# A change to a kernel

A Trainium2 kernel in raw Bass. Each change is traced through the code before it is run; then its result is given, and at the end why.

## The inputs

From the reference program:

~~~python
D_MODEL = 1024
BATCH = 1
SEQ = 512
DEPTH = 1
CHUNK = 64
N_PREV_CHUNKS = 8
BAND_CHUNKS = N_PREV_CHUNKS + 1
N_HEADS = 16
HEAD_DIM = 64
D_ATTN = N_HEADS * HEAD_DIM
D_CONV = D_MODEL
CONV_WIDTH = 3
MAX_REL = 256
D_FF = 4 * D_MODEL
N_BRANCHES = 2
EPS = 1e-6
NEG_INF = -1e30
DEPTH_2 = 2
F32 = jnp.float32
N_MIXERS = 4
GRID_W = 64
MEM_LEN = 256
NORM_EPS = 1e-6
ATT_HEADS = 16
ATT_KV_HEADS = 4
ATT_HEAD_DIM = D_MODEL // ATT_HEADS
ATT_Q_W = ATT_HEADS * ATT_HEAD_DIM
ATT_KV_W = ATT_KV_HEADS * ATT_HEAD_DIM
ROPE_THETA = 10000.0
WINDOW = 128
ATT_BLOCK = 128
NA_ROWS_MAX = 8
NA_COLS = 16
NA_QCOLS = 16
NA_KCOLS = NA_QCOLS + NA_COLS
X_HEADS = 4
X_HEAD_DIM = 128
X_W = X_HEADS * X_HEAD_DIM
HG_KEY_DIM = 128
HG_HEADS = D_MODEL // HG_KEY_DIM
HG_VAL_DIM = D_MODEL // HG_HEADS
HG_W = HG_HEADS * HG_KEY_DIM
HG_CHUNK = 16
SSM_INNER = 2 * D_MODEL
SSM_HEAD_DIM = 64
SSM_HEADS = SSM_INNER // SSM_HEAD_DIM
SSM_GROUPS = 8
SSM_HEADS_PER_GROUP = SSM_HEADS // SSM_GROUPS
def setup_inputs(seed=0):
    out = dict(first_inputs(seed))
    for name, value in second_inputs(seed + 1).items():
        if name != "x":
            out[name + "_2"] = value
    return out
def setup_inputs(seed=0):
    import zlib
    import numpy as np
    out = dict(_drawn_inputs(seed))
    spreads = {}
    factors = {'q_norm_g': 8.0,
     'k_norm_g': 8.0,
     'conv_b': 4.901,
     'b_gate': 8.0,
     'mem_norm_g_2': 4.602,
     'a_sink_2': 8.0,
     'b_lb_logits_2': 60.632,
     'ffn_conv_b_2': 4.283,
     'b_norm_g_2': 8.0}
    for name, (base, spread) in spreads.items():
        noise = np.random.default_rng([zlib.crc32(name.encode()), seed]).standard_normal(out[name].shape)
        drawn = base * np.exp(spread * noise) if base else spread * noise
        out[name] = jnp.asarray(drawn.astype(out[name].dtype))
    for name, factor in factors.items():
        out[name] = (out[name] * factor).astype(out[name].dtype)
    return out
~~~

## The kernel

This version passes the check below. Parts that the changes do not touch are left out, as marked.

~~~python
import itertools
from contextlib import ExitStack
import numpy as np
import concourse.bass as bass
from concourse import mybir
F32 = mybir.dt.float32
F32R = mybir.dt.float32r
ALU = mybir.AluOpType
ACT = mybir.ActivationFunctionType
P = 128
T = 512
D = 1024
DT = D // P
BLOCKS = T // P
EPS = 1e-6
NEG = -1e30
# ... lines 17 to 19 left out
BANKS = 4
HEADS, HEAD_DIM, CHUNK, MAX_REL = 16, 64, 64, 256
# ... lines 22 to 24 left out
P_BUFS = 2 * (LOOK + 1)
# ... lines 26 to 28 left out
X_HEADS = 4
FF2 = 2816 // P
HG_HEADS, HG_CHUNK = 8, 16
CHUNKS = T // HG_CHUNK
BLOCK_CHUNKS = P // HG_CHUNK
TOKENS = ["q0", "q1", "k0", "k1", "v0", "v1"]
WIDE = {"ffn_in0": (4, 5, 6), "ffn_in1": (4, 5, 6), "b_in": (6, 5), "b_out": (4,)}
# ... lines 36 to 59 left out
CONST_W = _at
MASK_COLS = {}
_at = 0
for _name, _n in [(f"{d}{level}", P if level == 0 else P // 2) for d in "fb" for level in range(4)]:
# ... lines 64 to 69 stand in the diff
        self.first_slot, self.first_cb, self.prev = first_slot, first_cb, prev
        self.slots = cbs * kt // SLOT_TILES
        self.lead = name in LEAD
        self.free = None
# ... lines 74 to 79 left out
def place_accumulators(stages, names):
    last, turn = {}, 0
    for name in names:
        st = stages[name]
        st.banks, st.before = [], []
        for c in range(st.cbs):
            extra = BANKS <= c < BANKS + len(WIDE.get(name, ()))
            bank = WIDE[name][c - BANKS] if extra else turn % BANKS
            turn += not extra
            st.banks.append(bank)
            st.before.append(None if extra else last.get(bank))
            if not extra:
                last[bank] = (st, c)
class Order:
    def __init__(self, eng, own):
        self.eng, self.own, self.count, self.last = eng, own, {}, None
    def wait(self):
        if self.last is not None:
            self.eng.wait_ge(*self.last)
    def __call__(self, ins, sem=None):
        sem = self.own if sem is None else sem
# ... lines 101 to 106 left out
class Joined:
    def __init__(self, first, tiles, second):
        self.first, self.tiles, self.second = first, tiles, second
    def __getitem__(self, index):
        _, k, cols = index
        return self.first[:, k, cols] if k < self.tiles else self.second[:, k - self.tiles, cols]
class Unit:
    def __init__(self, q, k, width, bias, scale, sink, v, out_part, out_cols, last, dst, heads_bias=None):
        self.q, self.k, self.width, self.bias, self.scale, self.sink = q, k, width, bias, scale, sink
        self.v, self.out_part, self.out_cols, self.last, self.dst = v, out_part, out_cols, last, dst
        self.heads_bias = heads_bias
def build(nc, stream, x_in, mem_in, consts_in, rope_in, params_in, masks_in, ext_in, out):
# ... lines 119 to 128 left out
    with ExitStack() as ctx:
        def sem(name):
            return ctx.enter_context(nc.semaphore(name))
        KB = 1024
        base = (nc.sbuf_base + 63) // 64 * 64
        def sb(name, shape, offset, dtype=F32):
            return nc.alloc_sbuf_tensor_at(name, [P] + list(shape), dtype, offset=base + offset)
        w_raw = sb("w_raw", [RING, D], 0)
        w_lo = sb("w_lo", [RING, SLOT_TILES, P], 0, F32R)
        w_hi = sb("w_hi", [RING, SLOT_TILES, P], 24 * KB, F32R)
        x_res = sb("x_res", [DT, T], 48 * KB)
        h_hi = sb("h_hi", [DT, T], 64 * KB, F32R)
# ... lines 141 to 148 stand in the diff
        for name, n in [("zero", 1), ("k_g8", 1), ("half_gate_b", 16), ("lower", 16), ("one_less", 16), ("less_one", 16), ("eps_d", 1), ("eps_q", 1),
                        ("eps_v", 1), ("neg_sink", 16), ("neg_max", P_BUFS), ("row_sum", P_BUFS), ("sink_exp", P_BUFS), ("inv_sum", P_BUFS),
                        ("rms_tok", BLOCKS), ("rstd_tok", BLOCKS), ("eps_tok", BLOCKS),
                        ("head_sums", 16), ("head_root", 16), ("head_inv", 16), ("decay_f", CHUNKS), ("decay_b", CHUNKS),
                        ("block_f", BLOCKS), ("block_b", BLOCKS),
                        ("lb_exp", 32), ("root_warm", 1)]:
            small[name] = sb(name, [n], at)
            at += -(-4 * n // 32) * 32
        at = (at + 63) // 64 * 64
        rope = sb("rope", [2, T], at)
        ffn_tmp = sb("ffn_tmp", [2, T], at)
        at += 4 * KB
        rstd_in = sb("rstd_in", [T], at)
        at += 2 * KB
        arena = at
        assert base + arena + 96 * KB <= nc.sbuf_usable_end, (base + arena + 96 * KB, nc.sbuf_usable_end)
        def ar(name, shape, kb, dtype=F32):
            return sb(name, shape, arena + int(kb * KB), dtype)
# ... lines 167 to 189 left out
        up_hi, up_lo = Joined(x0_hi, 1, h_hi[:, 1:, :]), Joined(x0_lo, 1, h_lo[:, 1:, :])
        mem = ar("mem", [DT, MEM], 80)
        mem_k = [ar(f"mem_k{i}", [X_HEADS, MEM], 80 + 8 * i) for i in range(2)]
        mem_v = [ar(f"mem_v{i}", [MEM // P, X_HEADS * P], 84 + 8 * i) for i in range(2)]
# ... lines 194 to 200 stand in the diff
        xq = ar("xq", [X_HEADS, T], 48)
        probs2 = ar("probs2", [P_BUFS, T], 56)
        probs2_t = ar("probs2_t", [2, T], 68)
        y_all = sb("y_all", [DT, T], 64 * KB)
        hid_hi = ar("hid_hi", [FF2, T], 0, F32R)
        hid_lo = ar("hid_lo", [FF2, T], 44, F32R)
        hid_tmp = ar("hid_tmp", [FF2, T], 44)
# ... lines 208 to 221 stand in the diff
        end_f, end_b = ar("end_f", [3 * CHUNKS + 2], 93.5), ar("end_b", [3 * CHUNKS + 2], 95.5)
        def const(name, n=P):
            c = CONST_COLS[name]
            return consts[:, c:c + n]
# ... lines 226 to 229 left out
        ps_s = [ctx.enter_context(nc.psum_tensor(f"ps_s{i}", [P, T], F32)) for i in range(2)]
        ps_t = ctx.enter_context(nc.psum_tensor("ps_t", [P, T], F32))
        ps_o = ctx.enter_context(nc.psum_tensor("ps_o", [P, T], F32))
# ... lines 233 to 312 left out
        hg_k = [sem(f"hg_k{d}") for d in range(2)]
        hg_st = sem("hg_st")
        hg_ket = sem("hg_ket")
        hg_s = sem("hg_s")
# ... lines 317 to 342 left out
        for layer in range(2):
            for h in range(X_HEADS):
                for t in range(BLOCKS):
                    units_x[layer].append(Unit(
# ... lines 347 to 349 left out
                        dst=o2[:, h + (0 if layer else DT), :]))
# ... lines 351 to 377 left out
        def _(sp):
            sp.dma_start(w_raw[:, 0, :], stream[0]).then_inc(loaded[0], 16)
            for i, part in enumerate(map(slice, X_CUTS[:-1], X_CUTS[1:])):
                sp.dma_start(x_res[:, part, :], x_in[:, part, :]).then_inc(x_loaded[i], 16)
# ... lines 382 to 385 left out
            sp.dma_start(masks_f32[:], masks_in).then_inc(masks_loaded, 16)
# ... lines 387 to 396 left out
        def _(pool):
            def split(slot):
# ... lines 399 to 405 left out
                else:
                    hi_done, first = hi_made, 2 * (slot - len(ACT_SLOTS) * (slot > ACT_SLOTS[0]))
                    for half in (slice(0, D // 2), slice(D // 2, D)):
                        nc.gpsimd.tensor_copy(hi[:, half], raw[:, half]).then_inc(hi_made, 1)
# ... lines 410 to 425 left out
        def _(pe):
# ... lines 427 to 437 left out
            def three_passes(st, ps, s, t, x_hi, x_lo, k, cols, done=1):
# ... lines 439 to 441 left out
                mm = nc.tensor.matmul(ps, lo, x_hi[:, k, 0:cols], start=False, stop=(k == st.kt - 1))
                if t == SLOT_TILES - 1 and done:
                    mm.then_inc(slot_done, done)
# ... lines 445 to 534 left out
            def transpose_v(st, c, src, blocks=BLOCKS):
# ... lines 536 to 538 left out
                for b in range(blocks):
                    mm = nc.tensor.transpose(ps_t[:, b * P:(b + 1) * P], src[:, b * P:(b + 1) * P], const("ident"))
                mm.then_inc(vt_done, 1)
            def scores(units, j):
# ... lines 543 to 548 left out
                for b in range(blocks):
                    cols = slice(b * P, (b + 1) * P)
                    for i, u in enumerate(pair):
                        mm = nc.tensor.matmul(ps_s[i][:, cols], u.q, u.k[:, cols], start=True, stop=True)
                        if b == blocks - 1:
                            mm.then_inc(s_ready, 1)
            def attention(units, p, p_t, also, begun=0):
                u0 = n["unit"]
                def turn(i):
# ... lines 558 to 560 left out
                    src = p[:, (u0 + i) % P_BUFS, :]
                    for b in range(u.width // P):
                        mm = nc.tensor.transpose(ps_t[:, b * P:(b + 1) * P], src[:, b * P:(b + 1) * P], const("ident"))
                    mm.then_inc(pt_made, 1)
                def weigh(j):
# ... lines 566 to 572 left out
                    for b, i in order if rows < P else sorted(order, key=lambda at: at[1]):
                        u = pair[i]
                        mm = nc.tensor.matmul(ps_o[u.out_part:u.out_part + rows, u.out_cols[0]:u.out_cols[1]], u.v[b],
                                              p_t[:, (u0 + 2 * j + i) % 2, b * P:(b + 1) * P],
                                              start=(b == 0), stop=(b == blocks - 1))
                        if b == blocks - 1:
                            mm.then_inc(pv_done, 1)
# ... lines 580 to 595 left out
            def tokens(g, x_hi, x_lo, ready, then):
                st = stages[TOKENS[g]]
                for s in range(st.slots):
                    slot = st.first_slot + s
                    pe.wait_ge(split_made, slot + 1)
                    for b in range(BLOCKS):
# ... lines 602 to 604 left out
                        for half in range(2):
# ... lines 606 to 613 left out
                            mm = nc.tensor.matmul(out_, x_hi[:, k, cols], lo, start=False, stop=(k == st.kt - 1))
                        if b == BLOCKS - 1:
                            mm.then_inc(slot_done, 1)
                        elif s == st.slots - 1:
                            mm.then_inc(tok_made, 1)
                        then(s * BLOCKS + b)
            def first_sums(at):
# ... lines 621 to 624 left out
                if at == 13:
                    take_t(rms_tok_made, 1)
                    pe.wait_ge(rms_ready, 1)
                    for b in range(BLOCKS):
                        mm = nc.tensor.transpose(ps_t[:, b * P:(b + 1) * P], rms[:, b * P:(b + 1) * P], const("ident"))
                    mm.then_inc(rms_turned, 1)
            def turn_tokens(g, at):
                if at in (2, 4, 6, 8):
# ... lines 633 to 636 left out
                    for c in range(BANKS):
                        cols = slice(c * P, (c + 1) * P)
                        mm = nc.tensor.transpose(ps_t[:, cols], qk_tok[:, i % 2, cols], const("ident"))
                    mm.then_inc(qk_turned, 1)
# ... lines 641 to 661 left out
            for half in range(2):
                looped(stages[f"up{half}"], 4, up_hi, up_lo, ready=waits_for(h_ready, n["h"]), then=early_norm)
                looped(stages[f"down{half}"], 4, u_hi, u_lo, ready=waits_for(u_ready, half * HALF))
            n["h"] += DT
            def square_sums(src, last):
                for b in range(BLOCKS):
                    mm = nc.tensor.matmul(ps_t[:, b:b + 1], src[:, b * P:(b + 1) * P], const("ones")[:, 0:1],
# ... lines 669 to 674 left out
            def last_block(st, x_hi, x_lo, sq, then):
# ... lines 676 to 692 left out
                for b in range(BLOCKS):
                    mm = nc.tensor.matmul(ps_o[:, b * P:(b + 1) * P], rstd[:, b:b + 1].to_broadcast([P, P]), const("ident"),
                                          start=True, stop=True)
                mm.then_inc(y_rstd, 1)
# ... lines 697 to 767 left out
            def head_in(h, j):
                if h < HG_HEADS:
                    first = (X_HEADS + 5 * h) * DT
# ... lines 771 to 774 left out
            def out_lead(k, done=1):
                pe.wait_ge(o_ready, DT + 12 + k + 1)
                lead_step(stages["b_out"], k, o_hi3, o_lo2, done=done)
            first = X_HEADS * DT
            block_at(st, X_HEADS, h_hi, h_lo)
            summed_norm()
            block_at(st, X_HEADS + 1, h_hi, h_lo)
            block_tiles(st, first + 2 * DT, first + B_IN_CUT[0], h_hi, h_lo)
            pe.wait_ge(st.free, X_HEADS + 2)
            attention(units_x[1], probs2, probs2_t, {
# ... lines 785 to 826 stand in the diff
                    mm = nc.tensor.transpose(ps_t[:, b * P:(b + 1) * P], hg_block_k[d][:, b * P:(b + 1) * P], const("ident"))
                mm.then_inc(hg_ket, 1)
# ... lines 829 to 835 stand in the diff
                    mm = nc.tensor.matmul(bank[:, b * P:(b + 1) * P], [hg_ke_f, hg_ke_b][d][:, src, :], hg_v[:, src, :],
                                          start=True, stop=True)
                mm.then_inc(hg_u, 1)
            def head_sum(h):
# ... lines 840 to 843 left out
            def head_out(h):
                pe.wait_ge(hg_chain, h + 1)
                out_free()
                for b in range(BLOCKS):
                    cols = slice(b * P, (b + 1) * P)
                    parts = [(hg_v[:, b, :], hg_s_f[:, b, :]), (hg_v[:, b, :], hg_s_b[:, b, :])]
                    if b:
                        parts.append((hg_state_f[:, b - 1, :], hg_qb_f[:, cols]))
                    if b < BLOCKS - 1:
                        parts.append((hg_state_b[:, b, :], hg_qb_b[:, cols]))
                    for i, (left, right) in enumerate(parts):
                        mm = nc.tensor.matmul(ps_o[:, cols], left, right, start=(i == 0), stop=(i == len(parts) - 1))
                mm.then_inc(hg_o, 1)
                n["o"] += 1
            v0 = n["v"]
# ... lines 859 to 864 stand in the diff
                    head_out(h - 1)
                transpose_v(st, X_HEADS + 5 * h + 1, hg_in[h % 2][:, 1, :])
                if h == HG_HEADS - 1:
                    head_sum(h - 1)
                head_in(h + 1, 2)
                if 0 < h < HG_HEADS - 1:
# ... lines 871 to 878 left out
                    head_in(1, 4)
                head_scores(h, 1)
                head_keys(h, 1)
# ... lines 882 to 891 stand in the diff
            head_sum(HG_HEADS - 1)
            block_tiles(st, lead_tiles + 4, lead_tiles + early, o_hi3, o_lo2, done=0)
            out_lead(11, done=1 + early // SLOT_TILES)
            block_tiles(st, lead_tiles + early, lead_tiles + st.kt, o_hi3, o_lo2)
            mixer_out(st, o_hi3, stages["ffn_in1"], BANKS + 1)
            conv_mlp(1)
        @block.scalar
        def _(act):
            n = {"sq": 0, "y": 0, "rms": 0, "unit": 0, "rstd": 0, "x": 0, "next": 0}
            def squared(src, cols=T, sq=square):
# ... lines 902 to 904 left out
                nc.scalar.activation(sq[:, n["sq"] % bufs, 0:cols], src, ACT.Square).then_inc(sq_ready, 1)
                n["sq"] += 1
            def post_norm(st, sq=square):
                for i in range(DT):
# ... lines 909 to 912 left out
                    if i < DT - 1:
                        act.wait_ge(st.free, i + 1)
                        src = y_all[:, i, :]
                    else:
                        nc.scalar.activation(small["root_warm"][:], small["eps_d"][:], ACT.Sqrt)
                        act.wait_ge(slot_done, st.made(i))
                        src = banks[st.banks[i]][:]
                    nc.scalar.activation(sq[:, i % 2, :] if i else ps_t[:], src, ACT.Square).then_inc(y_sq, 1)
                n["y"] += 1
                root(n["y"], 1.0 / D, small["eps_d"][:], BLOCKS, summed=y_sum)
            def root(sums, scale, eps, cols=T, dst=rms, summed=sq_used):
# ... lines 924 to 926 left out
                nc.scalar.activation(dst[:, 0:cols], ps_t[:, 0:cols], ACT.Sqrt, scale=scale, bias=eps).then_inc(rms_ready, 1)
                n["rms"] += 1
            def x_half(i, gain, dst=None):
                nc.scalar.activation(h_hi[:, i, :] if dst is None else dst, x_res[:, i, :], ACT.Copy, scale=gain(i)).then_inc(x_hi_made, 1)
            def x_square(i, dst=None):
                if dst is None:
                    if i >= 2:
                        act.wait_ge(x_sq_used, (DT - 1) * (n["x"] // DT) + i - 1)
                    dst = square[:, i % 2, :]
                nc.scalar.activation(dst, x_res[:, i, :], ACT.Square).then_inc(x_sq, 1)
# ... lines 937 to 939 left out
            def attention(units, p, p_t, also, between=None):
# ... lines 941 to 974 left out
                def out_of(j):
                    if units[2 * j + 1].last:
                        act.wait_ge(pv_done, u0 + 2 * j + 2)
                        nc.scalar.activation(units[2 * j + 1].dst, ps_o[:], ACT.Copy).then_inc(o_copied, 1)
# ... lines 979 to 991 left out
            for part, (first, end) in enumerate(zip(X_CUTS[:-1], X_CUTS[1:])):
                act.wait_ge(x_loaded[part], 16)
# ... lines 994 to 1046 left out
            for i in range(2 * HALF):
                t_ = u_tmp[:, i % 2, :]
                act.wait_ge(stages[f"up{i // HALF}"].free, i % HALF + 1)
                nc.scalar.activation(t_, t_, ACT.Square).then_inc(u_squared, 1)
# ... lines 1051 to 1053 left out
                nc.scalar.activation(u_hi[:, i % HALF, :], t_, ACT.Copy).then_inc(u_hi_made, 1)
# ... lines 1055 to 1057 left out
            def gelus(layer):
                for i in range(FF2):
                    act.wait_ge(conv_ready, layer * FF2 + i + 1)
                    t_ = ffn_tmp[:, i % 2, :]
                    nc.scalar.activation(t_, t_, ACT.Gelu_apprx_tanh).then_inc(gelu_ready, 1)
                    act.wait_ge(hid_made, layer * FF2 + i + 1)
                    nc.scalar.activation(hid_hi[:, i, :], t_, ACT.Copy).then_inc(hid_hi_made, 1)
# ... lines 1065 to 1084 left out
            for i in range(10):
                src = q_win[:, i, :] if i < DT else k_win[:, i - DT, :]
# ... lines 1087 to 1119 left out
            def head_act(h, j, func, done):
                if 0 <= h < HG_HEADS:
                    act.wait_ge(st.free, X_HEADS + 5 * h + j + 1)
                    t_ = hg_in[h % 2][:, j, :]
                    nc.scalar.activation(t_, t_, func).then_inc(done, 1)
# ... lines 1125 to 1145 left out
            def head_forget(h):
                if h == HG_HEADS:
                    return
                for d, key in enumerate([hg_key_f, hg_key_b]):
                    i = 8 * d + h
                    act.wait_ge(hg_sig, 2 * h + d + 1)
                    if h:
                        act.wait_ge(hg_k[d], h)
                    nc.scalar.activation(key[:], hg_in[h % 2][:, 2 + d, :], ACT.Identity, scale=small["less_one"][:, i:i + 1],
                                         bias=small["one_less"][:, i:i + 1]).then_inc(hg_key[d], 1)
            def head_rest(h, d):
                act.wait_ge(hg_rest, 2 * h + d + 1)
                end, near, rest = (end_f, end_b)[d][:, 1:CHUNKS + 1], (near_f, near_b)[d][:], hg_in[h % 2][:, 2 + d, :]
                nc.scalar.activation(small["decay_" + "fb"[d]][:], end, ACT.Exp)
                nc.scalar.activation(near, near, ACT.Exp)
                nc.scalar.activation(rest, rest, ACT.Exp).then_inc(hg_rest_exp, 1)
            def round_slot(h, at):
                slot = ACT_SLOTS[0] + 5 * h + at
                if slot in ACT_SLOTS:
# ... lines 1165 to 1167 left out
                    for half in (slice(0, D // 2), slice(D // 2, D)):
                        nc.scalar.activation(hi[:, half], w_raw[:, s, half], ACT.Copy).then_inc(act_hi, 1)
# ... lines 1170 to 1172 left out
            for h in range(HG_HEADS):
# ... lines 1174 to 1180 left out
                for d, (qd, grow) in enumerate([(hg_qd_f, hg_grow_f), (hg_qd_b, hg_grow_b)]):
                    act.wait_ge(hg_cum, 2 * h + d + 1)
                    b_ = hg_in[h % 2][:, 2 + d, :]
                    nc.scalar.activation(qd[:], b_, ACT.Exp).then_inc(hg_exp, 1)
                    nc.scalar.activation(grow[:], b_, ACT.Exp, scale=-1.0).then_inc(hg_exp, 1)
# ... lines 1186 to 1211 left out
        def _(dve):
            step = Order(dve, dve_own)
            n = {"y": 0, "rms": 0, "v": 0, "unit": 0, "sink": 0, "o": 0, "x": 0, "x_hi": DT}
            def split(src, hi, lo, sem_, gain=None):
                step.wait()
                if gain is None:
                    step(nc.vector.tensor_copy(hi, src))
                    step.wait()
                    step(nc.vector.tensor_tensor(lo, src, f32(hi), ALU.subtract), sem_)
                else:
                    step(nc.vector.tensor_scalar(hi, src, gain, None, ALU.mult))
                    step.wait()
                    step(nc.vector.scalar_tensor_tensor(lo, src, gain, f32(hi), ALU.mult, ALU.subtract), sem_)
# ... lines 1225 to 1238 left out
            def x_sum(i):
# ... lines 1240 to 1242 left out
                done = x_sq_used if i < DT - 1 else x_total
# ... lines 1244 to 1254 left out
            def add_norm(gain, next_gain=None, summed=True):
# ... lines 1256 to 1265 left out
                def rest(i):
# ... lines 1267 to 1291 left out
            def scaled(st, c, dst, factor=None):
# ... lines 1293 to 1295 left out
                src, by = banks[st.banks[c]][:, 0:cols], rstd_in[:, 0:cols]
# ... lines 1297 to 1310 left out
            def attention(units, p, also):
# ... lines 1312 to 1324 left out
                def scales(j):
# ... lines 1326 to 1337 left out
                    for i in range(2):
                        part = p[:, b + i, 0:units[2 * j + i].width]
# ... lines 1340 to 1357 left out
            for dst, value in [("eps_d", EPS), ("eps_q", HEAD_DIM * EPS), ("eps_v", EPS)]:
                step.wait()
                step(nc.vector.memset(small[dst][:], value), setup_done if dst == "eps_v" else None)
            dve.wait_ge(params_loaded, 16)
            for part, (first, end) in enumerate(zip(X_CUTS[:-1], X_CUTS[1:])):
                dve.wait_ge(x_loaded[part], 16)
# ... lines 1364 to 1376 left out
            step.wait()
            step(nc.vector.reciprocal(small["rstd_tok"][:], small["rms_tok"][:]), rms_tok_made)
            lb = lambda d, l: params[:, PARAM_COLS["lb_logits"] + 16 * d + 8 * l:PARAM_COLS["lb_logits"] + 16 * d + 8 * l + 8]
# ... lines 1380 to 1387 stand in the diff
                step.wait()
                c = PARAM_COLS["b_gate"]
                step(nc.vector.tensor_scalar(small["half_gate_b"][:], params[:, c:c + 16], 0.5, None, ALU.mult))
# ... lines 1391 to 1397 left out
            def tok_sums(i):
                cols = slice(8 * (i % 2), 8 * (i % 2) + 8)
# ... lines 1400 to 1403 left out
            def tok_norm(i):
                g, b = divmod(i, BLOCKS)
                cols = slice(8 * (i % 2), 8 * (i % 2) + 8)
# ... lines 1407 to 1442 left out
            def conv(c):
                i, part = divmod(c, 3)
                t_, u = ffn_tmp[:, 0, :], ffn_tmp[:, 1, :]
# ... lines 1446 to 1518 left out
            def conv_mlp(layer, next_gain, summed=True):
                invert_rms(rstd_in)
                st = stages[f"ffn_in{layer}"]
                def conv(i):
                    g, t_ = hid_tmp[:, i, :], ffn_tmp[:, i % 2, :]
# ... lines 1524 to 1532 left out
                def hidden(i):
                    up, t_ = hid_tmp[:, i, :], ffn_tmp[:, i % 2, :]
# ... lines 1535 to 1553 left out
            def split_out(i, o_hi, taken=None):
                if taken is not None:
                    dve.wait_ge(o_copied, taken)
                split(o2[:, i, :], o_hi[:, i, 0:T], o_lo2[:, i, :], o_ready)
# ... lines 1558 to 1560 left out
            for c in range(XQ_FIRST):
# ... lines 1562 to 1568 left out
                for i in plan.get(c, []):
                    dst, turned = q_win[:, i, :] if i < DT else k_win[:, i - DT, :], normed[:, i % 2, :]
# ... lines 1571 to 1618 left out
            for i in range(DT):
                also[X_FIRST + i].append(lambda i=i: split_out(i, o_hi2, first_o + i + 1))
            for j in range(X_HEADS - 1):
                also[X_FIRST + max(DT, BLOCKS * (j + 1) + 1)].append(lambda j=j: split_out(DT + j, o_hi2, first_o + DT + j + 1))
            attention(units_win + units_x[0], probs2, also)
            split_out(DT + X_HEADS - 1, o_hi2, n["o"])
# ... lines 1625 to 1628 left out
            for j in range(X_HEADS):
                scaled(st, j, xq[:, j, :])
            def head_in(h, j):
                if h < HG_HEADS:
                    scaled(st, X_HEADS + 5 * h + j, hg_in[h % 2][:, j, :])
# ... lines 1634 to 1642 stand in the diff
            dve.wait_ge(pv_done, n["unit"])
            by_chunk = lambda ap: ap.rearrange("p (c t) -> p c t", t=HG_CHUNK)
            key, qd, grow, qb = (hg_key_f, hg_key_b), (hg_qd_f, hg_qd_b), (hg_grow_f, hg_grow_b), (hg_qb_f, hg_qb_b)
            small_of = lambda name, d: small[name + "_" + "fb"[d]]
            for t_ in [end_f, end_b]:
                step.wait()
                step(nc.vector.memset(t_[:], 0.0))
            def near_of(d, side, level):
                return (near_f, near_b)[d][:, (3 * side + level) * CHUNKS:(3 * side + level + 1) * CHUNKS]
            def head_states(h):
                for d, state in enumerate([hg_state_f, hg_state_b]):
                    dve.wait_ge(hg_u, 2 * h + d + 1)
                    blk = small_of("block", d)
                    u_ = ps_s[1 - d][:, 0:(BLOCKS - 1) * P].rearrange("p (b n) -> p b n", n=P)
                    for i in range(BLOCKS - 1):
                        b = BLOCKS - 2 - i if d else i
                        done = hg_chain if d and i == BLOCKS - 2 else None
                        step.wait()
                        if i == 0:
                            step(nc.vector.tensor_copy(state[:, b, :], u_[:, b, :]), done)
                        else:
                            over = b + d
                            step(nc.vector.scalar_tensor_tensor(state[:, b, :], state[:, b + 2 * d - 1, :], blk[:, over:over + 1],
                                                                u_[:, b, :], ALU.mult, ALU.add), done)
# ... lines 1667 to 1674 left out
            def head_decays(h, d):
# ... lines 1676 to 1680 left out
                for side in range(2):
                    back = d != side
                    way = slice(None, None, -1) if back else slice(None)
                    at_, reset = (2, 2 * CHUNKS) if back else (0, 0)
                    to = near[:, 3 * side * CHUNKS:3 * (side + 1) * CHUNKS]
# ... lines 1686 to 1691 left out
                step(nc.vector.tensor_tensor(by_chunk(b_), end[:, 1:CHUNKS + 1].unsqueeze(2).to_broadcast(
                    [P, CHUNKS, HG_CHUNK]), by_chunk(b_), ALU.subtract), hg_rest)
            def head_queries(h, d):
# ... lines 1695 to 1697 left out
                step(nc.vector.tensor_tensor(qd[d][:], qd[d][:], hg_in[h % 2][:, 0, :], ALU.mult))
                step.wait()
                step(nc.vector.tensor_tensor(grow[d][:], grow[d][:], key[d][:], ALU.mult))
            def decayed(dst, src, d, side, level, half, done=None):
                by = near_of(d, side, level)
                if half is None:
                    src, dst, by = by_chunk(src), by_chunk(dst), by.unsqueeze(2).to_broadcast([P, CHUNKS, HG_CHUNK])
                else:
# ... lines 1706 to 1712 stand in the diff
                step(nc.vector.tensor_tensor(dst, src, by, ALU.mult), done)
            def head_levels(h, d):
                rest = hg_in[h % 2][:, 2 + d, :]
# ... lines 1716 to 1724 stand in the diff
                    dve.wait_ge(hg_o, h)
                for d in range(2):
                    decayed(qb[d][:], qd[d][:], d, 0, 2, None)
                    before, decay, blk = near_of(d, 0, 2), small_of("decay", d), small_of("block", d)
                    at_ = slice(0 if d else BLOCK_CHUNKS - 1, None, BLOCK_CHUNKS)
# ... lines 1730 to 1765 stand in the diff
                step(nc.vector.scalar_tensor_tensor(o2[:, X_HEADS + h, :], ps_o[:], param("b_norm_g", h), ffn_tmp[:, 1, :], ALU.mult, ALU.mult),
                     o_taken)
                dve.wait_ge(hg_silu_g, h + 1)
                step.wait()
                step(nc.vector.tensor_tensor(o2[:, X_HEADS + h, :], o2[:, X_HEADS + h, :], hg_in[h % 2][:, 4, :], ALU.mult), hg_normed)
            x_o = n["o"]
            for s_ in (hg_s_f, hg_s_b):
                step.wait()
                step(nc.vector.memset(s_[:], 0.0))
            for h in range(HG_HEADS):
# ... lines 1776 to 1786 left out
                head_scores(h, 0)
                head_in(h + 1, 2)
                head_blocks(h)
                if h:
# ... lines 1791 to 1805 stand in the diff
            mixer_out(1)
            conv_mlp(1, None)
def weight_tiles(w):
    k, n = w.shape
# ... lines 1810 to 1812 left out
def span_mask(i, half, d):
    queries = i[i // half % 2 == (1 if d == "f" else 0)]
    keys_in = i // half % 2 == (0 if d == "f" else 1)
    return keys_in[:, None] & (i[:, None] // half // 2 == queries[None, :] // half // 2)
def shape_constants():
# ... lines 1818 to 1820 left out
    half = HEAD_DIM // 2
    for m in range(P):
        if m % HEAD_DIM < half:
            rot[m + half, m] = -1.0
        else:
            rot[m - half, m] = 1.0
    mask = lambda keep: np.where(keep, 0.0, NEG)
# ... lines 1828 to 1834 left out
    keep = {"f0": (q // HG_CHUNK == k // HG_CHUNK) & (q <= k), "b0": (q // HG_CHUNK == k // HG_CHUNK) & (q >= k),
            **{f"{d}{level}": span_mask(i, HG_CHUNK << (level - 1), d) for d in "fb" for level in range(1, 4)}}
    masks = np.concatenate([keep[c] for c in MASK_COLS], 1).astype(np.float32)
# ... lines 1838 to 1841 left out
def layout(a):
# ... lines 1843 to 1850 left out
    cols = np.concatenate([np.arange(h * HEAD_DIM, (h + 1) * HEAD_DIM) for h in perm])
# ... lines 1852 to 1864 left out
    at = 0
# ... lines 1866 to 1879 left out
    consts, rope, masks = shape_constants()
# ... lines 1881 to 1892 left out
~~~

## The check

Each version is built for the chip and then run in the instruction-level simulator with its race detector on. The run must end, and the outputs must be finite and agree with the reference within bounds. A version can fail by a data race, a semaphore race, a deadlock, NaN or inf, wrong values, a read of memory that it has not written, or a refusal by the build. The simulator fills memory that was never written with NaN and refuses most reads of bytes that still belong to an earlier tile.

## Change 1, to the kernel above

~~~diff
--- before.py
+++ after.py
@@ -64,6 +64,7 @@
     MASK_COLS[_name] = _at
     _at += _n
 MASK_W = _at
+KEEP_COLS = {name: P * i for i, name in enumerate(["f0", "b0", "1", "2", "3"])}
 class Stage:
     def __init__(self, name, cbs, kt, first_slot, first_cb, prev):
         self.name, self.cbs, self.kt = name, cbs, kt
@@ -141,8 +142,8 @@
         h_lo = sb("h_lo", [DT, T], 80 * KB, F32R)
         consts = sb("consts", [CONST_W], 96 * KB)
         at = 96 * KB + -(-4 * CONST_W // 32) * 32
-        masks = sb("masks", [MASK_W], at, mybir.dt.uint8)
-        at += -(-MASK_W // 32) * 32
+        masks = sb("masks", [P * len(KEEP_COLS)], at, mybir.dt.uint8)
+        at += -(-P * len(KEEP_COLS) // 32) * 32
         params = sb("params", [PARAM_W], at)
         at += -(-4 * PARAM_W // 32) * 32
         small = {}
@@ -194,7 +195,8 @@
         o2 = ar("o2", [12, T], 0)
         o_lo2 = ar("o_lo2", [12, T], 0, F32R)
         o_hi2 = ar("o_hi2", [12, T], 24, F32R)
-        o_hi3 = Joined(ar("o_hi_x", [X_HEADS, T], 24, F32R), X_HEADS, sb("o_hi_heads", [HG_HEADS, T], 80 * KB, F32R))
+        o_hi3 = Joined(ar("o_hi_x", [X_HEADS - 1, T], 84, F32R), X_HEADS - 1,
+                       Joined(ar("o_hi_x3", [1, T], 24, F32R), 1, sb("o_hi_heads", [HG_HEADS, T], 80 * KB, F32R)))
         q_win = ar("q_win", [DT, T], 24)
         k_win = ar("k_win", [2, T], 40)
         v_win = ar("v_win", [BLOCKS, KV_HEADS * HEAD_DIM], 44)
@@ -208,14 +210,14 @@
         masks_f32 = ar("masks_f32", [MASK_W], 92)
         hg_in = [ar(f"hg_in{i}", [5, T], 24 + 10 * i) for i in range(2)]
         hg_v = ar("hg_v", [BLOCKS, P], 44)
-        (hg_key_f, hg_key_b, hg_qd_f, hg_qd_b, hg_grow_f, hg_grow_b, hg_qb_f, hg_qb_b) = [
-            ar(n, [T], 46 + 2 * i) for i, n in enumerate(
-                ["hg_key_f", "hg_key_b", "hg_qd_f", "hg_qd_b", "hg_grow_f", "hg_grow_b", "hg_qb_f", "hg_qb_b"])]
+        (hg_key_f, hg_key_b, hg_grow_f, hg_grow_b, hg_qb_f, hg_qb_b) = [
+            ar(n, [T], 46 + 2 * i) for i, n in enumerate(["hg_key_f", "hg_key_b", "hg_grow_f", "hg_grow_b", "hg_qb_f", "hg_qb_b"])]
+        hg_qd_both = ar("hg_qd_both", [2, T + HG_CHUNK], 58)
+        hg_qd_b, hg_qd_f = [hg_qd_both[:].rearrange("p x u -> p (x u)")[:, i * T:(i + 1) * T] for i in range(2)]
         hg_s_f, hg_s_b, hg_ke_f, hg_ke_b = [ar(n, [BLOCKS, P], 62 + 2 * i) for i, n in enumerate(
             ["hg_s_f", "hg_s_b", "hg_ke_f", "hg_ke_b"])]
-        hg_level_q = [ar(f"hg_level_q{d}", [2, T // 2], 70 + 2 * d) for d in range(2)]
-        hg_level_k = [ar(f"hg_level_k{d}", [2, T], 74 + 4 * d) for d in range(2)]
-        hg_block_k = [ar(f"hg_block_k{d}", [T], 82 + 2 * d) for d in range(2)]
+        hg_level_q, hg_level_k = ar("hg_level_q", [2, T], 70), ar("hg_level_k", [3, T], 74)
+        hg_block_k = [ar(f"hg_block_k{d}", [T], 80 + 2 * d) for d in range(2)]
         hg_state_f = ar("hg_state_f", [BLOCKS - 1, P], 90)
         hg_state_b = ar("hg_state_b", [BLOCKS - 1, P], 92)
         near_f, near_b = ar("near_f", [6 * CHUNKS], 94), ar("near_b", [6 * CHUNKS], 94.75)
@@ -785,42 +787,38 @@
                 i - LOOK: [lambda a=a, end=end: block_tiles(st, first + a, first + end, h_hi, h_lo)]
                 for i, (a, end) in enumerate(zip(B_IN_CUT[:-1], B_IN_CUT[1:]))})
             def head_scores(h, part):
-                pe.wait_ge(hg_k[min(part, 1)], h + 1)
-                qd, key, rest = (hg_qd_f, hg_qd_b), (hg_grow_f, hg_grow_b), hg_in[h % 2][:, 2:4, :]
-                def own(d, bank, at):
-                    for b in range(BLOCKS):
-                        mm = nc.tensor.matmul(bank[:, at + b * P:at + (b + 1) * P], key[d][:, b * P:(b + 1) * P],
-                                              qd[d][:, b * P:(b + 1) * P], start=True, stop=True)
-                    return mm
-                def level(d, i, bank, at):
-                    half = HG_CHUNK << i
+                qd, grow = (hg_qd_f, hg_qd_b), (hg_grow_f, hg_grow_b)
+                def own(d, bank):
                     for b in range(BLOCKS):
                         cols = slice(b * P, (b + 1) * P)
-                        if i == 0:
-                            k_ = rest[:, d, cols]
-                            q_ = qd[d][:, cols].rearrange("p (s x t) -> p s x t", x=2, t=half)[:, :, 1 - d, :]
+                        mm = nc.tensor.matmul(bank[:, cols], grow[d][:, cols], qd[d][:, cols], start=True, stop=True)
+                    mm.then_inc(hg_st, 1)
+                def level(i, bank):
+                    for b in range(BLOCKS):
+                        cols = slice(b * P, (b + 1) * P)
+                        if i:
+                            q_ = hg_level_q[:, i - 1, cols]
                         else:
-                            k_, q_ = hg_level_k[d][:, i - 1, cols], hg_level_q[d][:, i - 1, b * P // 2:(b + 1) * P // 2]
-                        mm = nc.tensor.matmul(bank[:, at + b * P // 2:at + (b + 1) * P // 2], k_, q_, start=True, stop=True)
-                    return mm
+                            q_ = hg_qd_both[:, :, cols].rearrange("p x (s u) -> p s x u", u=2 * HG_CHUNK)[:, :, :, 0:HG_CHUNK]
+                        mm = nc.tensor.matmul(bank[:, cols], hg_level_k[:, i, cols], q_, start=True, stop=True)
+                    mm.then_inc(hg_st, 1)
                 if part == 0:
+                    pe.wait_ge(hg_k[0], h + 1)
                     if h:
                         pe.wait_ge(hg_chain, h)
                     else:
                         pe.wait_ge(s_used, n["unit"])
-                    own(0, ps_s[0], 0)
-                    level(0, 0, ps_s[1], 0)
-                    mm = level(0, 1, ps_s[1], T // 2)
+                    own(0, ps_s[0])
+                elif part == 1:
+                    pe.wait_ge(hg_k[1], h + 1)
+                    level(0, ps_s[1])
+                    pe.wait_ge(hg_s, 5 * h + 1)
+                    level(1, ps_s[0])
                 else:
-                    pe.wait_ge(hg_s, 3 * h + part)
-                    if part == 1:
-                        level(0, 2, ps_s[0], 0)
-                        level(1, 2, ps_s[0], T // 2)
-                        level(1, 0, ps_s[1], 0)
-                        mm = level(1, 1, ps_s[1], T // 2)
-                    else:
-                        mm = own(1, ps_s[0], 0)
-                mm.then_inc(hg_st, 1)
+                    pe.wait_ge(hg_s, 5 * h + 2)
+                    level(2, ps_s[1])
+                    pe.wait_ge(hg_s, 5 * h + 3)
+                    own(1, ps_s[0])
             def head_keys(h, d):
                 take_t(hg_ke, 2 * h + d + 1)
                 for b in range(BLOCKS):
@@ -829,7 +827,7 @@
             def head_updates(h, d):
                 bank = ps_s[1 - d]
                 pe.wait_ge(v_ready, v0 + h + 1)
-                pe.wait_ge(hg_s, 3 * h + 2 + d)
+                pe.wait_ge(hg_s, 5 * h + 4 + d)
                 pe.wait_ge(hg_ke, 2 * h + d + 1)
                 for b in range(BLOCKS - 1):
                     src = b + d
@@ -859,6 +857,7 @@
             for h in range(HG_HEADS):
                 head_in(h + 1, 0)
                 if h:
+                    head_updates(h - 1, 0)
                     head_updates(h - 1, 1)
                 head_in(h + 1, 1)
                 if h:
@@ -882,10 +881,10 @@
                 if h:
                     head_in(h + 1, 4)
                 head_scores(h, 2)
-                head_updates(h, 0)
-            head_updates(HG_HEADS - 1, 1)
             st = stages["b_out"]
             lead_tiles, early = BANKS * st.kt, st.kt - 1
+            head_updates(HG_HEADS - 1, 0)
+            head_updates(HG_HEADS - 1, 1)
             out_lead(10)
             head_out(HG_HEADS - 1)
             block_tiles(st, lead_tiles, lead_tiles + 4, o_hi3, o_lo2)
@@ -1380,8 +1379,16 @@
             ex = lambda d, l: small["lb_exp"][:, 16 * d + 8 * l:16 * d + 8 * l + 8]
             def later_constants():
                 dve.wait_ge(masks_loaded, 16)
-                step.wait()
-                step(nc.vector.tensor_copy(masks[:], masks_f32[:]))
+                for d, name in enumerate("fb"):
+                    c, m = KEEP_COLS[name + "0"], MASK_COLS[name + "0"]
+                    step.wait()
+                    step(nc.vector.tensor_copy(masks[:, c:c + P], masks_f32[:, m:m + P]))
+                    for level in range(1, 4):
+                        half = HG_CHUNK << (level - 1)
+                        c, m = KEEP_COLS[str(level)], MASK_COLS[name + str(level)]
+                        step.wait()
+                        step(nc.vector.tensor_copy(masks[:, c:c + P].rearrange("p (s x t) -> p s x t", x=2, t=half)[:, :, 1 - d, :],
+                                                   masks_f32[:, m:m + P // 2].rearrange("p (s t) -> p s t", t=half)))
                 step.wait()
                 c = PARAM_COLS["sink"]
                 step(nc.vector.tensor_scalar(small["neg_sink"][:], params[:, c:c + HEADS], -1.0, None, ALU.mult))
@@ -1634,9 +1641,6 @@
                 else:
                     for i in [(4, 5), (), (6, 7), (8, 9), (10,)][j]:
                         split_out(i, o_hi3)
-            for t_ in hg_level_k:
-                step.wait()
-                step(nc.vector.memset(t_[:], 0.0))
             head_in(0, 0)
             head_in(0, 1)
             attention(units_x[1], probs2, {min(b_in_turn(j), len(units_x[1]) - 1): [lambda j=j: head_in(0, j)] for j in range(2, 5)})
@@ -1706,7 +1710,7 @@
                     m = 2 << level
                     pick = lambda ap: ap.rearrange("p (s x c t) -> p s x c t", x=2, c=m, t=HG_CHUNK)[:, :, half]
                     src = pick(src)
-                    dst = pick(dst) if side else dst.rearrange("p (s c t) -> p s c t", c=m, t=HG_CHUNK)
+                    dst = pick(dst)
                     by = by.rearrange("p (s x c) -> p s x c", x=2, c=m)[:, :, half].unsqueeze(3).to_broadcast(
                         [P, CHUNKS // m // 2, m, HG_CHUNK])
                 step.wait()
@@ -1716,9 +1720,12 @@
                 dve.wait_ge(hg_rest_exp, 2 * h + d + 1)
                 step.wait()
                 step(nc.vector.tensor_tensor(rest, rest, key[d][:], ALU.mult))
+                own_half = lambda ap: ap.rearrange("p (s x t) -> p s x t", x=2, t=HG_CHUNK)[:, :, d, :]
+                step.wait()
+                step(nc.vector.tensor_copy(own_half(hg_level_k[:, 0, :]), own_half(rest)))
                 for level in range(2):
-                    decayed(hg_level_q[d][:, level, :], qd[d][:], d, 0, level, 1 - d)
-                    decayed(hg_level_k[d][:, level, :], rest, d, 1, level, d)
+                    decayed(hg_level_q[:, level, :], qd[d][:], d, 0, level, 1 - d)
+                    decayed(hg_level_k[:, level + 1, :], rest, d, 1, level, d)
                 decayed(hg_block_k[d][:], rest, d, 1, 2, None, hg_k[d])
             def head_blocks(h):
                 if h:
@@ -1730,36 +1737,20 @@
                     step.wait()
                     step(nc.vector.tensor_tensor(blk[:], before[:, at_], decay[:, at_], ALU.mult))
             def head_scores(h, part):
-                dve.wait_ge(hg_st, 3 * h + part + 1)
-                into = [hg_s_f, hg_s_b]
-                def keep(d, level, bank, at, done=None):
-                    m = MASK_COLS["fb"[d] + str(level)]
-                    mask = masks[:, m:m + (P if level == 0 else P // 2)]
-                    if level == 0:
-                        dst = into[d][:]
-                        dims = [P, BLOCKS, P]
-                        src = bank[:, at:at + T].rearrange("p (b n) -> p b n", n=P)
-                        mask = mask.unsqueeze(1).to_broadcast(dims)
-                    else:
-                        half = HG_CHUNK << (level - 1)
-                        spans = P // half // 2
-                        dst = into[d][:].rearrange("p b (s x t) -> p b s x t", x=2, t=half)[:, :, :, 1 - d, :]
-                        src = bank[:, at:at + T // 2].rearrange("p (b s t) -> p b s t", b=BLOCKS, t=half)
-                        mask = mask.rearrange("p (s t) -> p s t", t=half).unsqueeze(1).to_broadcast(
-                            [P, BLOCKS, spans, half])
-                    step.wait()
-                    step(nc.vector.copy_predicated(dst, mask, src), done)
+                def keep(name, into, bank):
+                    nth = ["f0", "1", "2", "3", "b0"].index(name)
+                    mask = masks[:, KEEP_COLS[name]:KEEP_COLS[name] + P].unsqueeze(1).to_broadcast([P, BLOCKS, P])
+                    dve.wait_ge(hg_st, 5 * h + nth + 1)
+                    step.wait()
+                    step(nc.vector.copy_predicated(into[:], mask, bank[:].rearrange("p (b n) -> p b n", n=P)), hg_s)
                 if part == 0:
-                    keep(0, 0, ps_s[0], 0)
-                    keep(0, 1, ps_s[1], 0)
-                    keep(0, 2, ps_s[1], T // 2, hg_s)
+                    keep("f0", hg_s_f, ps_s[0])
                 elif part == 1:
-                    keep(0, 3, ps_s[0], 0)
-                    keep(1, 3, ps_s[0], T // 2)
-                    keep(1, 1, ps_s[1], 0)
-                    keep(1, 2, ps_s[1], T // 2, hg_s)
+                    keep("1", hg_s_f, ps_s[1])
+                    keep("2", hg_s_f, ps_s[0])
                 else:
-                    keep(1, 0, ps_s[0], 0, hg_s)
+                    keep("3", hg_s_f, ps_s[1])
+                    keep("b0", hg_s_b, ps_s[0])
             def head_out(h):
                 dve.wait_ge(hg_rstd, h + 1)
                 step.wait()
@@ -1791,15 +1782,10 @@
                     head_out(h - 1)
                 head_in(h + 1, 3)
                 head_scores(h, 1)
-                if h == HG_HEADS - 2:
-                    split_out(0, o_hi3, x_o)
                 head_in(h + 1, 4)
-                if h == HG_HEADS - 2:
-                    split_out(1, o_hi3, x_o)
                 head_scores(h, 2)
-                if h == HG_HEADS - 2:
-                    split_out(2, o_hi3, x_o)
-                    split_out(3, o_hi3, x_o)
+                if 1 <= h < X_HEADS or h == HG_HEADS - 2:
+                    split_out(min(h, X_HEADS) - 1, o_hi3, x_o)
             head_states(HG_HEADS - 1)
             head_out(HG_HEADS - 1)
             split_out(X_HEADS + HG_HEADS - 1, o_hi3)
~~~

### Trace

1. Hunks in order.
 - `KEEP_COLS`: five names, 128 columns each.
 - `masks`: width `MASK_W` becomes `P * 5`.
 - `o_hi3`: planes 0 to 2 move to arena 84 KB, plane 3 to 24 KB, the rest unchanged.
 - Several `hg_*` arena buffers move. `hg_qd_both` is `[2, T + 16]`, `hg_level_q` is `[2, T]`, `hg_level_k` is `[3, T]`, and both level buffers are shared by both directions.
 - PE `head_scores`: five increments of `hg_st` per head, banks `ps_s[0]` and `ps_s[1]`.
 - `head_updates`: waits on `hg_s` at `5 * h + 4 + d`, and both calls now come one iteration later.
 - Vector: mask construction, loss of the `hg_level_k` memset, `decayed`, `head_levels`, `head_scores`, the place of `split_out`.

2. Masks. The old width is 2 * (128 + 3 * 64) = 640, and the new one is 5 * 128 = 640, so nothing behind `masks` moves. For level 1 (`half` 16) the destination view `[:, :, 1 - d, :]` is [128, 4, 16] and the source is 64 columns split the same way. `span_mask` lists queries in increasing order, those of half 1 for "f" and half 0 for "b". The two directions together write all 128 columns of "1", "2" and "3", and "f0" and "b0" are copied whole. Every mask byte has a writer.

3. Does `hg_qd_both` run into `hg_s_f`? It has 2 * 528 * 4 = 4224 bytes from 58 KB, so its last 128 bytes are the first 32 floats of `hg_s_f`. The two views stop at flat elements 511 (`hg_qd_b`) and 1023 (`hg_qd_f`). The level-0 operand has x step 528, s step 32 and 16 elements of u. For x = 1, b = 3, s = 3 the last element is 528 + 384 + 96 + 15 = 1023. The tail is never touched. The element at x = 1 is 528 = 512 + 16, which is element 16 of `hg_qd_f`, the start of an odd chunk; x = 0 is an even chunk of `hg_qd_b`. Output columns s * 32 + x * 16 + u are the natural query order. Each later dimension steps inside the partition, as the Trainium skill's SBUF page requires.

4. The removed memset: is any of `hg_level_k` unwritten? Plane 0 gets `own_half(rest)` with index d, even chunks from d = 0 and odd from d = 1. Planes 1 and 2 get `pick(dst)` with half d. `hg_level_q` gets half 1 - d. After both `head_levels` calls all are full. PE reads them only after `pe.wait_ge(hg_k[1], h + 1)`, which the last instruction of `head_levels(h, 1)` increments. Full coverage replaces the zeros.

5. Values. For level "2" (`half` 32), a query in half 1 holds the forward decay and allowed keys in half 0 hold forward `rest`; a query in half 0 and keys in half 1 hold the backward pair. Level 0 of `decayed` has m = 2 chunks = 32 tokens, matching mask "2"; level 1 has 64, matching "3". Wrongly paired products fall outside the mask. All cross-chunk scores now sit in `hg_s_f` and only "b0" in `hg_s_b`; `head_out` on PE adds both against `hg_v`, so the sum is unchanged. Both are set to 0.0 before the loop, and each head rewrites the same masked set.

6. Semaphores for head 0. PE: own(0) makes `hg_st` 1 in `ps_s[0]`; level(0) makes 2 in `ps_s[1]`; level(1) waits `hg_s` 1 and makes 3 in `ps_s[0]`; level(2) waits 2 and makes 4 in `ps_s[1]`; own(1) waits 3 and makes 5 in `ps_s[0]`. Vector: "f0" waits 1, "1" waits 2, "2" waits 3, "3" waits 4, "b0" waits 5, each then incrementing `hg_s`. Each rewrite of a bank waits for the read of that bank. Head 3 adds 15 to each value, head 7 adds 35. `head_updates(h, 0)` writes `ps_s[1]` after 5h + 4 ("3" read), and `(h, 1)` writes `ps_s[0]` after 5h + 5. The collision rule in the Trainium skill's PSUM page is kept.

7. level(0) no longer waits on `hg_s` for `ps_s[1]`. Its last reader is `head_states(h - 1)`, whose d = 0 reads precede the d = 1 step that increments `hg_chain`. PE waited `hg_chain` at h in part 0; at head 0 it waited `s_used`. Ordered.

8. Can the interleave lock? PE part 1 needs `hg_s` 5h + 1, which vector part 0 gives. Vector part 1 needs only 5h + 3 of `hg_st`, all from PE part 1. Vector then takes `head_in(h + 1, 4)`, which PE issues before part 2. Part 2 waits 5h + 2 and 5h + 3, both already given. The moved update needs `hg_s` 5(h - 1) + 4, given at the end of vector iteration h - 1; `head_updates(h - 1, 1)` stood at that spot already with the corresponding wait. After head 7 both updates precede `head_out(7)`, and vector's `head_states(7)` waits for them. No cycle appears.

9. `hg_qd_f` is now read in part 1, later than before. Could scalar overwrite it for head h + 1? It waits `hg_cum`, which depends on the h + 1 gates. Vector brings those in by `head_in(h + 1, 2)` and `head_in(h + 1, 3)`, after part 0; every later vector line of that iteration is printed and none makes decays. They belong to the next iteration, after part 2 waited `hg_st` 5h + 5, beyond every score matmul. The same wait frees `hg_level_q` and `hg_level_k`.

10. Placement. `hg_level_q` 70 to 74, `hg_level_k` 74 to 80, `hg_block_k` 80 to 84, `o_hi_x` 84 to 90, `hg_state_f` from 90 KB: disjoint. `mem_v0` and `mem_k1` beneath are finished by `dve.wait_ge(pv_done, n["unit"])`. `hg_qd_both` lies on `probs2`, also finished by that wait, since scalar's write follows a vector increment after it. Definitions at lines 167 to 189 are left out, so another live user of 86 to 90 KB cannot be excluded by print.

11. `split_out`: h = 1, 2, 3 give planes 0, 1, 2; h = 6 gives min(6, 4) - 1 = 3; then 4 to 10 from `head_in(8, j)` and 11 after the loop. The order of `o_ready` is kept, so `DT + 12 + k + 1` keeps its meaning. Plane 3 lands at 24 to 26 KB, over plane 0 of `hg_in[0]`, the query of head 6, which `head_queries(6, d)` consumed earlier on vector; head 8 does not exist. The nested `Joined` maps k = 3 to `o_hi_x3` and k = 4 to `o_hi_heads` plane 0. `hid_tmp` reaches 88 KB but belongs to `conv_mlp(0)`, before `b_in`, and `conv_mlp(1)`, after `b_out`.

12. Operand legality. The copies are SBUF to SBUF, and the predicated copy has one PSUM input and the [P, 4, 128] shape of the old level 0. The PE moving operand has three free dimensions, within the 4-D layout. PE writes 128 columns of one bank per matmul.

13. No printed line yields a fault. The riskiest new access is the level-0 read across `hg_qd_both`, closed on bounds by the end at 1023 and on order by `hg_k[1]` and `hg_st` 5h + 5. The remaining doubt is unseen use of 86 to 90 KB and unseen waits on `hg_s`. The forecast is a pass.

Verdict before the run: it passes the check (chance of passing: 80 in 100).

### Result

The version passed the check.

## Why change 1 passed

A near version read memory that it had not written, or went out of bounds:

~~~text
RuntimeError: Attempt to read data for sbuf tensor hg_qd_both_152 (id: 109) accessed memory that's potentially conflicting with
  - hg_qd_b_138 (line 136, 
~~~

From that version to this one:

~~~diff
--- before.py
+++ after.py
@@ -211,12 +211,12 @@
         hg_in = [ar(f"hg_in{i}", [5, T], 24 + 10 * i) for i in range(2)]
         hg_v = ar("hg_v", [BLOCKS, P], 44)
-        (hg_key_f, hg_key_b, hg_qd_b, hg_qd_f, hg_grow_f, hg_grow_b, hg_qb_f, hg_qb_b) = [
-            ar(n, [T], 46 + 2 * i) for i, n in enumerate(
-                ["hg_key_f", "hg_key_b", "hg_qd_b", "hg_qd_f", "hg_grow_f", "hg_grow_b", "hg_qb_f", "hg_qb_b"])]
+        (hg_key_f, hg_key_b, hg_grow_f, hg_grow_b, hg_qb_f, hg_qb_b) = [
+            ar(n, [T], 46 + 2 * i) for i, n in enumerate(["hg_key_f", "hg_key_b", "hg_grow_f", "hg_grow_b", "hg_qb_f", "hg_qb_b"])]
+        hg_qd_both = ar("hg_qd_both", [2, T + HG_CHUNK], 58)
+        hg_qd_b, hg_qd_f = [hg_qd_both[:].rearrange("p x u -> p (x u)")[:, i * T:(i + 1) * T] for i in range(2)]
         hg_s_f, hg_s_b, hg_ke_f, hg_ke_b = [ar(n, [BLOCKS, P], 62 + 2 * i) for i, n in enumerate(
             ["hg_s_f", "hg_s_b", "hg_ke_f", "hg_ke_b"])]
         hg_level_q, hg_level_k = ar("hg_level_q", [2, T], 70), ar("hg_level_k", [3, T], 74)
         hg_block_k = [ar(f"hg_block_k{d}", [T], 80 + 2 * d) for d in range(2)]
-        hg_qd_both = ar("hg_qd_both", [2, T + HG_CHUNK], 50)
         hg_state_f = ar("hg_state_f", [BLOCKS - 1, P], 90)
         hg_state_b = ar("hg_state_b", [BLOCKS - 1, P], 92)
~~~

The easiest place to break is the level-0 operand on the Tensor engine, which reads both directions' queries through one tensor: `q_ = hg_qd_both[:, :, cols].rearrange(...)`. The bytes are written under `hg_qd_b` and `hg_qd_f`. What keeps this right is `hg_qd_b, hg_qd_f = [hg_qd_both[:].rearrange("p x u -> p (x u)")[:, i * T:(i + 1) * T] for i in range(2)]`: writer names and reader are one tensor.

In the near version `hg_qd_b` and `hg_qd_f` were separate `ar` tensors at 50 and 52 KB, and `hg_qd_both` a third laid over them at 50 KB. The matmul's addresses held the wanted numbers, but under another tensor's name. The message says so: a read for `hg_qd_both` hit memory conflicting with `hg_qd_b`. The deciding rule, that the simulator refuses most reads of bytes that still belong to an earlier tile, comes from the check and the message, not a skill page.

The new place, 58 KB, makes the tensor's 4224 bytes reach 128 bytes into `hg_s_f`. The read's last element is 528 + 384 + 96 + 15 = 1023, byte 4095, so that tail is untouched. The wait `pe.wait_ge(hg_k[1], h + 1)` orders the read after both directions' vector work.

On a chip. No chip run of this version is shown, and a pass in the simulator leaves that open.

The trace in hindsight. The forecast was right. Steps 3 and 9 decided it: bounds at element 1023, and reuse held back until `hg_st` reaches 5h + 5. Step 3 spoke of "The two views" but did not say that being views of one tensor is what makes the read lawful; the near version's failure lies exactly there, so that risk was closed only in part. Step 1 is wrong that both `head_updates` calls now come one iteration later: by the diff only the d = 0 call moved, and `head_updates(h - 1, 1)` already stood there, as step 8 says. Step 9 rested on left-out lines for `hg_cum`, and step 10 on left-out definitions. The result settles, for the checker, the doubts about other users of 86 to 90 KB and about unseen waits on `hg_s`.

To carry over. When a read is widened to span two neighbouring buffers through a new tensor, check that the writers' names are views of that same tensor, not separate tensors at the same address, and count the last element where the tensor's end overlaps the next buffer.
